# A change to a kernel

A Trainium2 kernel in Tile for eight cores. Each change is traced through the code before it is run; then its result is given, and at the end why.

## The inputs

From the reference program:

~~~python
D_MODEL = 2048
BATCH = 1
SEQ = 256
DEPTH = 1
CTX_LEN = 256
GRID_W = 64
N_BRANCH = 4
BRANCH_W = D_MODEL // N_BRANCH
GROUP_W = 128
N_GROUPS = BRANCH_W // GROUP_W
N_IN_SLICES = 8
IN_W = N_IN_SLICES * BRANCH_W
POOL_WINDOWS = (2, 4, 8, 16)
CHUNK = 128
CONV_W = 4
LRU_C = 8.0
NA_HEADS = N_GROUPS
NA_HEAD_DIM = GROUP_W
NA_WIN_R = 8
NA_WIN_C = 16
D_FF = -(-(8 * D_MODEL) // (3 * 256)) * 256
EPS = 1e-6
NEG_INF = -1e30
kernel_name = "hybrid_pool_sgu_rglru_natten_gated_merge"
_drawn_inputs = setup_float32
def setup_float32(seed: int = 0) -> dict:
    key = jax.random.key(0)
    ks = jax.random.split(key, 32)
    f32 = jnp.float32
    D = D_MODEL
    def nrm(k, shape, std):
        return jax.random.normal(k, shape, f32) * std
    a_c = jax.random.uniform(ks[21], (DEPTH, 2, BRANCH_W), f32, 0.9, 0.999)
    a_base = a_c ** (1.0 / LRU_C)
    return {
        "x": nrm(ks[0], (BATCH, SEQ, D), 1.0),
        "c": nrm(ks[1], (BATCH, D), 1.0),
        "ctx": nrm(ks[2], (BATCH, CTX_LEN, D), 1.0),
        "c_ctx": nrm(ks[3], (D,), 1.0),
        "w_mod": nrm(ks[4], (DEPTH, D, 6 * D), 0.5 * D ** -0.5),
        "b_mod": nrm(ks[5], (DEPTH, 6 * D), 0.02),
        "g_mix": 1.0 + nrm(ks[6], (DEPTH, D), 0.02),
        "g_ffn": 1.0 + nrm(ks[7], (DEPTH, D), 0.02),
        "g_final": 1.0 + nrm(ks[8], (D,), 0.02),
        "w_in": nrm(ks[9], (DEPTH, D, IN_W), D ** -0.5),
        "w_pool": nrm(ks[10], (DEPTH, N_GROUPS, GROUP_W, GROUP_W), GROUP_W ** -0.5),
        "pool_scale": 1.0 + nrm(ks[11], (DEPTH, BRANCH_W), 0.1),
        "gmlp_ln_g": 1.0 + nrm(ks[12], (DEPTH, BRANCH_W), 0.02),
        "w_sp": nrm(ks[13], (DEPTH, N_GROUPS, CHUNK, CHUNK), CHUNK ** -0.5),
        "b_sp": 1.0 + nrm(ks[14], (DEPTH, N_GROUPS, CHUNK), 0.1),
        "conv_w": nrm(ks[15], (DEPTH, CONV_W, BRANCH_W), CONV_W ** -0.5),
        "conv_b": nrm(ks[16], (DEPTH, BRANCH_W), 0.02),
        "w_rg": nrm(ks[17], (DEPTH, 2, N_GROUPS, GROUP_W, GROUP_W), GROUP_W ** -0.5),
        "b_rg": nrm(ks[18], (DEPTH, 2, BRANCH_W), 0.1),
        "w_ig": nrm(ks[19], (DEPTH, 2, N_GROUPS, GROUP_W, GROUP_W), GROUP_W ** -0.5),
        "b_ig": nrm(ks[20], (DEPTH, 2, BRANCH_W), 0.1),
        "lru_lam": jnp.log(a_base) - jnp.log1p(-a_base),
        "rpb": nrm(ks[22], (DEPTH, NA_HEADS, 2 * NA_WIN_R - 1, 2 * NA_WIN_C - 1), 0.1),
        "w_branch": nrm(ks[23], (DEPTH, N_BRANCH, BRANCH_W, D), BRANCH_W ** -0.5),
        "w_gate": nrm(ks[24], (DEPTH, D, N_BRANCH, D), D ** -0.5),
        "w_out": nrm(ks[25], (DEPTH, D, D), D ** -0.5),
        "w_ffn_gate": nrm(ks[26], (DEPTH, D, D_FF), D ** -0.5),
        "w_ffn_up": nrm(ks[27], (DEPTH, D, D_FF), D ** -0.5),
        "w_ffn_down": nrm(ks[28], (DEPTH, D_FF, D), D_FF ** -0.5),
    }
def setup_float32(seed=0):
    import zlib
    import numpy as np
    out = dict(_drawn_inputs(seed))
    spreads = {}
    factors = {'g_mix': 5.79,
     'g_ffn': 33.597,
     'g_final': 23.021,
     'pool_scale': 14.576,
     'gmlp_ln_g': 67.16,
     'b_sp': 14.015,
     'b_rg': 23.971,
     'b_ig': 20.673,
     'rpb': 200.0,
     'conv_b': 10.387}
    for name, (base, spread) in spreads.items():
        noise = np.random.default_rng([zlib.crc32(name.encode()), seed]).standard_normal(out[name].shape)
        drawn = base * np.exp(spread * noise) if base else spread * noise
        out[name] = __import__('jax').numpy.asarray(drawn.astype(out[name].dtype))
    for name, factor in factors.items():
        out[name] = (out[name] * factor).astype(out[name].dtype)
    return out
def setup_inputs():
    return {k: jnp.asarray(v).astype(jnp.bfloat16) for k, v in setup_float32(0).items()}
~~~

## The kernel

This version passes the check below. Parts that the changes do not touch are left out, as marked.

~~~python
from contextlib import ExitStack
from concourse import mybir
import concourse.bass as bass
AF = mybir.ActivationFunctionType
OP = mybir.AluOpType
BF = mybir.dt.bfloat16
F32 = mybir.dt.float32
ET = mybir.EngineType
AX = ("core_a", "core_b", "hbm")
GX = ("core_a", "core_b")
G8 = [list(range(8))]
EPS = 1e-6
NEG = -1e30
FB = 704
def input_shard_spec():
    return {
        "ctx": (None, AX, None),
        "w_gate": (None, None, None, AX),
        "w_branch": (None, None, None, AX),
        "w_out": (None, None, AX),
        "w_ffn_gate": (None, None, AX),
        "w_ffn_up": (None, None, AX),
# ... lines 23 to 37 left out
def kernel(tc, ins, outs):
    nc = tc.nc
    V, S, PE, PL, SP = nc.vector, nc.scalar, nc.tensor, nc.gpsimd, nc.sync
    es = ExitStack()
    with es:
        p1 = es.enter_context(tc.sbuf_pool(name="p1", bufs=1, reuse_waits="tile"))
        ring = es.enter_context(tc.sbuf_pool(name="ring", bufs=6))
        psp = es.enter_context(tc.psum_pool(name="psp", bufs=8))
        keep = late = fp = p1
        def bank(dt=F32):
            return psp.tile([128, 512] if dt == F32 else [128, 1024], dt, name="ps", tag="ps")
        hx = keep.tile([128, 8, 516], BF, name="hx")
        cx = keep.tile([128, 8, 512], BF, name="cx")
        m1g = keep.tile([128, 8, 4, 2], F32, name="m1g")
        m2g = keep.tile([128, 8, 4], F32, name="m2g")
        stg = keep.tile([128, 8, 4], F32, name="stg")
        ag = [keep.tile([128, 8, 6 + h, 128], BF, name=f"ag{h}") for h in range(2)]
        rx, rc = ag[0][:, :, 0:2, :].rearrange("p r a b -> p r (a b)"), ag[1][:, :, 5:7, :].rearrange("p r a b -> p r (a b)")
        yg = ag[1][:, :, 0:5, :].rearrange("p r a b -> p r (a b)")
        mgg = [hx[:, :, h * 256:h * 256 + 256].rearrange("p r (a b) -> p r a b", a=2) for h in range(2)]
        xg = [cx[:, :, h * 256:h * 256 + 256].rearrange("p r (a b) -> p r a b", a=2) for h in range(2)]
        fo0, fo = hx[:, :, 0:260], [cx[:, :, c * 130:c * 130 + 130] for c in range(2)]
        shared = [hx, cx, m1g, m2g, stg, *ag]
        cc = es.enter_context(tc.collective(replica_groups=G8, sems=21, shared_outs=[t[:] for t in shared]))
        incs = {}
        def send(i, dst, src, a2a=False):
            pat = "R p S f -> S p R f" if a2a else "R p f -> S p R f"
            if len(dst.shape) == 4:
                dst = dst.rearrange("p r a b -> p r (a b)")
            kw = {"rearrange": pat} if a2a else {"repeat": pat}
            incs[i] = (cc.remote_dma_broadcast_einops(dst, src, remote_sem=cc.sems[i], **kw), dst)
        def wait(i):
            inc, dst = incs[i]
            cc.wait_inc(cc.sems[i], inc, acquire=[dst])
# ... lines 72 to 75 left out
        xcn = ring.tile([128, 2, 2048], BF, name="rg", tag="rg")
        xc, xn = xcn[0:64, 0, :], xcn[0:64, 1, :]
        S.dma_start(out=xcn[32:64, 0, :], in_=ins["ctx"][0])
        vr1 = keep.tile([48, 128], BF, name="vr1")
        S.dma_start(out=vr1[0:16, :], in_=rows(ins["c"][0]))
        S.dma_start(out=vr1[16:32, :], in_=rows(ins["c_ctx"][:]))
        S.dma_start(out=vr1[32:48, :], in_=rows(ins["g_mix"][0]))
        ident = keep.tile([128, 128], BF, name="ident")
# ... lines 84 to 86 left out
        epst = keep.tile([128, 1], F32, name="epst")
        V.memset(epst[:], EPS)
        ones = keep.tile([128, 128], BF, name="ones")
        V.memset(ones[:], 1.0)
        tab = keep.tile([128, 3, 8], F32, name="tab")
# ... lines 92 to 96 left out
        cv = keep.tile([128, 3, 1], F32, name="cv")
        V.tensor_copy(cv[:], tab[:, :, bass.ds(pv, 1)])
        hw, hh, fl = cv[:, 0, :], cv[:, 1, :], cv[:, 2, :]
        vr2 = keep.tile([26, 128], BF, name="vr2")
        vr4 = keep.tile([8, 128], BF, name="vr4")
        vr3 = keep.tile([4, 128], BF, name="vr3")
        VC1 = keep.tile([128, 48], F32, name="VC1")
        VC2 = keep.tile([128, 38], F32, name="VC2")
        tiny = keep.tile([128, 2], F32, name="tiny")
        scr = keep.tile([1, 128], BF, name="scr")
        with tc.manual_schedule(engines={ET.PE, ET.SP, ET.Pool, ET.DVE, ET.Activation}):
            nthr = [0]
            def hold(ap):
                i = nthr[0]
                nthr[0] += 1
                SP.dma_start(out=scr[0:1, i * 2:i * 2 + 2], in_=ap[0:1, 0:2])
            hist = []
            def load(out, in_, probe, depth=3):
                if len(hist) >= depth and len(hist) % 2 == 0:
                    hold(hist[-depth])
                SP.dma_start(out=out, in_=in_)
                hist.append(probe)
            wgd = ins["w_gate"][0].rearrange("(k p) n c -> p k n c", p=128)
            gw = [ring.tile([128, 16, 256], BF, name="rg", tag="rg")]
# ... lines 121 to 125 left out
            for i in range(2):
                w = ring.tile([128, 8, 512], BF, name="rg", tag="rg")
# ... lines 128 to 134 left out
            T = st(1) * 1536 + st(2) * 512 + st(4) * 1536 + st(5) * 512 - st(7) * 1024
# ... lines 136 to 142 left out
            ss = keep.tile([64, 4], F32, name="ss")
            CUT = 1152
# ... lines 145 to 154 left out
            th32 = p1.tile([128, 32], F32, name="th32")
# ... lines 156 to 160 left out
            xs = p1.tile([128, 16, 32], BF, name="xs", tag="sel")
            cs_ = p1.tile([128, 16, 32], BF, name="cs_", tag="cs")
            V.tensor_copy(xs[:], pbv[:, :, 0, :])
            send(0, hx[:, :, 0:512], xs[:].rearrange("p a b -> p (a b)"))
            sc = keep.tile([128, 2, 16], BF, name="sc")
# ... lines 166 to 168 left out
            wf = p1.tile([128, 16, 2, FB], BF, name="wf")
            win_d = ins["w_in"][0].rearrange("(k p) c -> p k c", p=128)
            winw = wf[:].rearrange("p k u c -> p (k u c)")[:, 0:8192].rearrange("p (k c) -> p k c", k=16)
            def load_win(k0, k1):
                for c, off in ((0, offP), (256, offQ)):
                    SP.dma_start(out=winw[:, k0:k1, c:c + 256], in_=win_d[:, k0:k1, bass.ds(off, 256)])
            load_win(0, 4)
            m1 = p1.tile([128, 4, 2], F32, name="m1")
            negI = p1.tile([128, 128], BF, name="negI")
# ... lines 178 to 181 left out
            D = p1.tile([128, 2, 128], F32, name="D", tag="D")
            PL.iota(D[:], pattern=[[128, 2], [-1, 128]], base=0, channel_multiplier=1,
                    allow_small_or_imprecise_dtypes=True)
            tt = p1.tile([128, 128], F32, name="tt", tag="tt")
            PL.iota(tt[:], pattern=[[1, 128]], base=0, channel_multiplier=0, allow_small_or_imprecise_dtypes=True)
            zc = p1.tile([128, 2, 260], BF, name="zc", tag="zc")
# ... lines 188 to 206 left out
            xo = p1.tile([128, 2, 256], BF, name="xo", tag="lsum")
            SP.dma_start(out=xo[:], in_=ins["x"][0].rearrange("(t p) d -> p t d", p=128)[:, :, bass.ds(pd * 256, 256)])
            wpool = p1.tile([128, 128], BF, name="wpool")
            wsp = p1.tile([128, 128], BF, name="wsp")
            wrg = p1.tile([128, 128], BF, name="wrg")
            wig = p1.tile([128, 128], BF, name="wig")
            bspb = p1.tile([128, 128], BF, name="bspb")
            biasT = p1.tile([128, 4, 64], BF, name="biasT")
            def load256(view):
                w = ring.tile([128, 16, 256], BF, name="rg", tag="rg")
                for q in range(2):
                    load(w[:, q * 8:q * 8 + 8, :], view[:, q * 8:q * 8 + 8, :], w[0:1, q * 8, 0:16])
                return w
            wm = bank()
            for _ in range(7):
                PE.matmul(wm[:], ident[:], m1w[0][:, 0, :], start=True, stop=True)
            wait(0)
            wait(1)
            hT = p1.tile([128, 16, 256], BF, name="hT", tag="hT")
            cT = p1.tile([128, 16, 256], BF, name="cT", tag="cT")
            A1 = p1.tile([128, 2, 16], F32, name="A1")
            for s in range(2):
                V.scalar_tensor_tensor(A1[:, s, :].rearrange("p (a b) -> p a b", b=4), m1g[:, 4:8, :, s], 1.0,
                                       VC1[:, 32:48].rearrange("p (a b) -> p a b", b=4), op0=OP.add, op1=OP.mult)
            def modulate(s, ks):
                src, dst = ((hx, hT), (cx, cT))[s]
                for k in ks:
                    o_ = dst[:, k, :].rearrange("p (r t) -> p r t", r=8)
                    i_ = src[:, :, k * 32:k * 32 + 32]
                    bias = m1g[:, k // 4, k % 4, s:s + 1]
                    if k % 3 == 2 and (s == 0 or k > 8):
                        S.activation(o_, i_, AF.Identity, scale=A1[:, s, k:k + 1], bias=bias)
                    else:
                        V.tensor_scalar(o_, i_, A1[:, s, k:k + 1], bias, op0=OP.mult, op1=OP.add)
            modulate(0, range(16))
            S.copy(cs_[:], pbv[:, :, 1, :])
            send(2, cx[:], cs_[:].rearrange("p a b -> p (a b)"))
            wait(2)
            hold(cs_[0:1, 0, 0:16])
            SP.dma_start(out=gw[0][:, 8:16, :], in_=wgd[:, 8:16, 0, :])
# ... lines 247 to 252 left out
            hoff = p1.tile([128, 3], F32, name="hoff")
# ... lines 254 to 258 left out
            cnt = p1.tile([128, 128], F32, name="cnt", tag="cnt")
            rcn = p1.tile([128, 128], F32, name="rcn", tag="rcn")
            lo = p1.tile([128, 128], F32, name="lo", tag="lo")
# ... lines 262 to 265 left out
            bm = p1.tile([128, 2, 128], F32, name="bm", tag="bm")
            band = p1.tile([128, 2, 128], BF, name="band")
            be = p1.tile([128, 2, 128], F32, name="be", tag="be")
# ... lines 269 to 272 left out
            dg = p1.tile([128, 4, 128], BF, name="dg", tag="dg")
            for i in range(4):
                V.tensor_scalar(dg[:, i, :], ident[:], VC2[:, 24 + i:25 + i], None, op0=OP.mult)
            lk = p1.tile([128, 3], F32, name="lk")
# ... lines 277 to 286 left out
            sx = p1.tile([128, 2, 2, 2, 2, 128], BF, name="sx", tag="b4")
# ... lines 288 to 298 left out
            gw.append(ring.tile([128, 16, 256], BF, name="rg", tag="rg"))
# ... lines 300 to 306 left out
            st6 = p1.tile([128, 2, 6], F32, name="st6")
            mv = p1.tile([128, 2, 2], F32, name="mv")
# ... lines 309 to 320 left out
            gth = keep.tile([128, 2, 4, 256], BF, name="gth")
            gstate = [0, None]
            def fill(m):
                for _ in range(m):
                    i = gstate[0]
                    if i == 128:
                        return
                    n, cb, k = i // 32, i // 16 % 2, i % 16
                    if k == 0:
                        gstate[1] = bank()
                    PE.matmul(gstate[1][:, 0:256], gw[n][:, k, cb * 128:cb * 128 + 128], hT[:, k, :], start=k == 0, stop=k == 15)
                    if k == 15:
                        S.activation(gth[:, cb, n, :], gstate[1][:, 0:256], AF.Tanh, scale=0.5)
                    gstate[0] += 1
            wait(3)
            wait(15)
            bit = lambda e: nc.s_assert_within(e, 0, 3, skip_runtime_bounds_check_because="three times one bit of pid")
            g3 = bit((pv >> 2) * 3)
# ... lines 339 to 343 left out
            sel = p1.tile([128, 3, 2, 128], BF, name="sel", tag="sel")
            hv = p1.tile([128, 3, 128], BF, name="hv")
            uq = p1.tile([128, 256], BF, name="uq", tag="uq")
            cs = p1.tile([128, 3, 2, 128], BF, name="cs", tag="cs")
            stl = p1.tile([128, 2], F32, name="stl")
            sq = p1.tile([128, 2, 2, 2, 2, 128], BF, name="sq", tag="c4")
# ... lines 350 to 354 left out
            V.tensor_copy(sel[:].rearrange("p k t c -> p k (t c)"), rx[:, bass.ds(g3, 3), :])
            wait(5)
            hold(sq[0:1, 1, 1, 1, 1, 0:16])
            load(gw[2][:, 8:16, :], wgd[:, 8:16, 2, :], gw[2][0:1, 8, 0:16])
# ... lines 359 to 363 left out
            for i in range(2):
                w = ring.tile([128, 8, 512], BF, name="rg", tag="rg")
# ... lines 366 to 369 left out
            for i in range(2):
                S.copy(hv[:, i, :], rx[:, bass.ds(g0[2 * i], 1), bass.ds(hs, 128)].rearrange("p o c -> p (o c)"))
            S.copy(uq[:], rx[:, bass.ds(g0[1], 1), :].rearrange("p o c -> p (o c)"))
            S.activation(tiny[:, 1:2], epst[:], AF.Tanh)
            V.tensor_copy(stl[:], stg[:, 6, bass.ds(h2, 2)])
            V.tensor_scalar(hv[:, 2, :], rx[:, 6, bass.ds(hb, 128)], stl[:, 0:1], stl[:, 1:2], op0=OP.subtract, op1=OP.mult)
            kT = p1.tile([128, 512], BF, name="kT", tag="kT")
            qT = p1.tile([128, 128], BF, name="qT")
            zv = p1.tile([128, 512], BF, name="zv", tag="zv")
            wspT = p1.tile([128, 128], BF, name="wspT")
            uT = p1.tile([128, 128], BF, name="uT")
            gl = p1.tile([128, 256], BF, name="gl", tag="gl")
            glh = p1.tile([128, 2, 256], BF, name="glh")
            lg = p1.tile([128, 256], BF, name="lg", tag="lg")
            gq = p1.tile([128, 256], F32, name="gq")
            nmx = p1.tile([128, 3], F32, name="nmx")
            pr = p1.tile([128, 512], BF, name="pr", tag="pr")
            prT = p1.tile([128, 4, 128], BF, name="prT", tag="prT")
            ys = p1.tile([128, 640], BF, name="ys", tag="ys")
            sg = p1.tile([128, 128], F32, name="sg", tag="tt")
            po = p1.tile([128, 128], BF, name="po")
            lrA = p1.tile([128, 4, 512], F32, name="lrA", tag="cT")
            lrB = p1.tile([128, 4, 512], F32, name="lrB", tag="lrB")
            thr, thi, t2, aa = (lrA[:, i, :] for i in range(4))
            av, sqt, hf, hbk = (lrB[:, i, :] for i in range(4))
            X, C = slice(256, 512), slice(0, 256)
            def conv(s, w):
                for i in range(4):
                    PE.matmul(pz[:, w], dg[:, i, :], zc[:, s, i:i + 256], start=i == 0, stop=i == 3)
                S.activation(zv[:, w], pz[:, w], AF.Identity, bias=VC2[:, 28:29])
            def lru_gates(w):
                PE.matmul(pR[:, w], wrg[:], zv[:, w], start=True, stop=True)
                PE.matmul(pI[:, w], wig[:], zv[:, w], start=True, stop=True)
                S.activation(thr[:, w], pR[:, w], AF.Tanh, scale=0.5, bias=lk[:, 1:2])
                S.activation(av[:, w], thr[:, w], AF.Exp, scale=lk[:, 0:1], bias=lk[:, 0:1])
                S.activation(t2[:, w], thr[:, w], AF.Tanh, scale=lk[:, 0:1], bias=lk[:, 0:1])
                S.activation(thi[:, w], pI[:, w], AF.Tanh, scale=0.5, bias=lk[:, 2:3])
            def lru_v(w):
                V.tensor_tensor(aa[:, w], av[:, w], av[:, w], op=OP.mult)
                V.scalar_tensor_tensor(aa[:, w], aa[:, w], 1.0, t2[:, w], op0=OP.add, op1=OP.mult)
            fill(24)
            pz, pR, pI = bank(), bank(), bank()
            tX = bank(BF)
            for t in range(2):
                PE.transpose(tX[:, t * 128:t * 128 + 128], sel[:, 0, t, :], ident[:])
# ... lines 415 to 422 left out
            PE.transpose(tX[:, 896:1024], hv[:, 0, :], ident[:])
            tW = bank(BF)
            PE.transpose(tW[:, 0:128], wsp[:], ident[:])
            conv(1, X)
# ... lines 427 to 429 left out
            V.tensor_copy(uT[:], tX[:, 896:1024])
            V.tensor_copy(cs[:].rearrange("p k t c -> p k (t c)"), rc[:, bass.ds(g3, 3), :])
            fill(5)
            lru_gates(X)
            fill(1)
            tC = bank(BF)
            for t in range(2):
                PE.transpose(tC[:, t * 128:t * 128 + 128], cs[:, 0, t, :], ident[:])
            for t in range(2):
                PE.transpose(tC[:, 256 + t * 128:384 + t * 128], cs[:, 1, t, :], ident[:])
            V.tensor_tensor(gq[:], lg[:], lg[:], op=OP.mult)
            V.tensor_copy(zc[:, 0, 2:258], tC[:, 0:256])
            V.tensor_copy(kT[:, X], tC[:, 256:512])
            pG = bank()
            PE.matmul(pG[:, 0:128], hv[:, 2, :], wspT[:], start=True, stop=True)
            for t in range(2):
                PE.matmul(pG[:, 128:256], rx[:, 7, t * 128:t * 128 + 128], band[:, t, :], start=t == 0, stop=t == 1)
            conv(0, C)
            pS = bank()
            PE.matmul(pS[:], qT[:], kT[:], start=True, stop=False)
            PE.matmul(pS[:, 0:256], negI[:], biasT[:].rearrange("p j k -> p (j k)"), start=False, stop=True)
            fill(2)
            lru_v(X)
# ... lines 453 to 457 left out
            lru_v(C)
            S.activation(pr[:], pS[:], AF.Exp, bias=nmx[:, 0:1], accum_out=nmx[:, 1:2])
            S.activation(gq[:], gq[:], AF.Tanh, scale=0.7978845608028654)
            V.scalar_tensor_tensor(thi[:, C], thi[:, C], 1.0, zv[:, C], op0=OP.add, op1=OP.mult)
            for w in (C, X):
                S.activation(sqt[:, w], aa[:, w], AF.Sqrt, scale=-1.0)
            V.reciprocal(nmx[:, 2:3], nmx[:, 1:2])
            V.tensor_scalar(pr[:], pr[:], nmx[:, 2:3], None, op0=OP.mult)
# ... lines 466 to 469 left out
            fill(28)
            pP = bank(BF)
            for i in range(4):
                PE.transpose(pP[:, i * 128:i * 128 + 128], pr[:, i * 128:i * 128 + 128], ident[:])
            pY = bank()
            PE.matmul(pY[:, 128:256], wpool[:], po[:], start=True, stop=True)
            S.copy(prT[:].rearrange("p a b -> p (a b)"), pP[:, 0:512])
            S.activation(ys[:, 256:384], pY[:, 128:256], AF.Copy, scale=VC2[:, 32:33])
            V.scalar_tensor_tensor(thi[:, C], thi[:, C], 0.5, sqt[:, C], op0=OP.mult, op1=OP.mult)
            V.tensor_tensor_scan(hbk[:, 0:256][:, ::-1], av[:, 0:256][:, ::-1], thi[:, 0:256][:, ::-1], 0.0, op0=OP.mult, op1=OP.add)
# ... lines 480 to 484 left out
            for i in range(4):
                v_ = sel[:, 2, i, :] if i < 2 else cs[:, 2, i - 2, :]
                PE.matmul(pY[:, 0:128], v_, prT[:, i, :], start=i == 0, stop=i == 3)
            S.copy(ys[:, 0:128], pY[:, 0:128])
# ... lines 489 to 491 left out
            V.tensor_tensor(ys[:, 384:640], hf[:, X], hbk[:, X], op=OP.add)
            send(4, yg, ys[:])
            fgd = ins["w_ffn_gate"][0].rearrange("(k p) c -> p k c", p=128)
            fud = ins["w_ffn_up"][0].rearrange("(k p) c -> p k c", p=128)
            wfl = [(c, u, q) for c in ((0, 256), (256, 704)) for q in range(2) for u in range(2)]
            def load_wf(n, free=True):
                for _ in range(n):
                    (c0, c1), u, q = wfl.pop(0)
                    o_, i_ = wf[:, q * 8:q * 8 + 8, u, c0:c1], (fgd, fud)[u][:, q * 8:q * 8 + 8, c0:c1]
                    if free:
                        SP.dma_start(out=o_, in_=i_)
                    else:
                        load(o_, i_, wf[0:1, q * 8, u, c0:c0 + 16])
            hold(ys[0:1, 384:400])
            g1w = load256(wmod[:, :, bass.ds(pd * 256 + 4096, 256)])
            wo = load256(ins["w_out"][0].rearrange("(k p) c -> p k c", p=128))
            fill(128)
            xoT = keep.tile([128, 2, 256], BF, name="xoT")
            pb = bank(BF)
            for cb in range(2):
                for t in range(2):
                    PE.transpose(pb[:, cb * 256 + t * 128:cb * 256 + t * 128 + 128], xo[:, t, cb * 128:cb * 128 + 128], ident[:])
            S.copy(xoT[:].rearrange("p a b -> p (a b)"), pb[:, 0:512])
            lsum = p1.tile([128, 4, 256], BF, name="lsum", tag="lsum")
            ygv = yg.rearrange("p (g d) f -> p g d f", d=2)
            def merge(h):
                pmm = [bank(), bank()]
                for n in (0, 1, 3, 2):
                    for cb in range(2):
                        for g in range(4):
                            mov = {0: yg[:, 2 * g + h, 256:384], 1: yg[:, 2 * g + h, 128:256],
                                   3: yg[:, 2 * g + h, 0:128], 2: lsum[:, g, h * 128:h * 128 + 128]}[n]
                            PE.matmul(pmm[cb][:, n * 128:n * 128 + 128], wb[:, n * 4 + g, cb * 128:cb * 128 + 128], mov,
                                      start=g == 0, stop=g == 3)
                prod = p1.tile([128, 2, 4, 128], F32, name="prod", tag="b4")
                md = p1.tile([128, 2, 128], BF, name="md", tag=f"md{h}")
                for cb in range(2):
                    V.scalar_tensor_tensor(prod[:, cb], gth[:, cb, :, h * 128:h * 128 + 128], 1.0,
                                           pmm[cb][:].rearrange("p (n t) -> p n t", n=4), op0=OP.add, op1=OP.mult)
                V.tensor_tensor(prod[:, :, 0:2], prod[:, :, 0:2], prod[:, :, 2:4], op=OP.add)
                V.tensor_tensor(md[:], prod[:, :, 0], prod[:, :, 1], op=OP.add)
                send(6 + h, mgg[h], md[:].rearrange("p a b -> p (a b)"))
                hold(md[0:1, 0, 0:16])
                load_wf(1)
            wait(4)
            V.tensor_tensor(lsum[:], ygv[:, :, 0, 384:640], ygv[:, :, 1, 384:640], op=OP.add)
            merge(0)
            merge(1)
            pm2 = bank()
            for j in range(4):
                for k in range(16):
                    PE.matmul(pm2[:, j:j + 1], ssw[k // 8][:, k % 8, j * 128:j * 128 + 128], sc[:, 0, k:k + 1], start=k == 0, stop=k == 15)
            pv4 = bank(BF)
            PE.transpose(pv4[:, 0:8], vr4[:, :], ident[0:8, 0:8])
            V.tensor_copy(VC2[:, 16:24], pv4[:, 0:8])
            m2 = p1.tile([128, 4], F32, name="m2")
            V.scalar_tensor_tensor(m2[:], pm2[:, 0:4], 0.5, VC2[:, 16:20], op0=OP.mult, op1=OP.add)
            send(8, m2g[:], m2[:])
            pm1b = bank()
            for j in range(2):
                for k in range(16):
                    PE.matmul(pm1b[:, j:j + 1], g1w[:, k, j * 128:j * 128 + 128], sc[:, 0, k:k + 1], start=k == 0, stop=k == 15)
            gt1 = p1.tile([128, 2], F32, name="gt1")
            V.scalar_tensor_tensor(gt1[:], pm1b[:, 0:2], 0.5, VC2[:, 20:22], op0=OP.mult, op1=OP.add)
            V.tensor_scalar(gt1[:], gt1[:], 0.5, None, op0=OP.mult)
            xm = [p1.tile([128, 2, 128], BF, name=f"xm{h}") for h in range(2)]
            def outproj(h):
                pq = bank()
                for cb in range(2):
                    for kb in range(16):
                        PE.matmul(pq[:, cb * 128:cb * 128 + 128], wo[:, kb, cb * 128:cb * 128 + 128],
                                  mgg[h][:, kb // 2, kb % 2, :], start=kb == 0, stop=kb == 15)
                for cb in range(2):
                    V.scalar_tensor_tensor(xm[h][:, cb, :], pq[:, cb * 128:cb * 128 + 128], gt1[:, cb:cb + 1],
                                           xoT[:, cb, h * 128:h * 128 + 128], op0=OP.mult, op1=OP.add)
                send(9 + h, xg[h], xm[h][:].rearrange("p a b -> p (a b)"))
                hold(xm[h][0:1, 1, 0:16])
                load_wf(1)
            wait(6)
            wait(7)
            outproj(0)
            outproj(1)
            for i in (8, 9, 10):
                wait(i)
            m2f = m2g[:].rearrange("p a b -> p (a b)")
            A2 = p1.tile([128, 16], F32, name="A2")
            V.scalar_tensor_tensor(A2[:], m2f[:, 16:32], 1.0, VC2[:, 0:16], op0=OP.add, op1=OP.mult)
            load_wf(4, False)
            gfb = keep.tile([128, 256], BF, name="gfb")
            SP.dma_start(out=gfb[:], in_=ins["g_final"][bass.ds(pd * 256, 256)].partition_broadcast(128))
            wdt = [ring.tile([128, 16, 256], BF, name="rg", tag="rg") for _ in range(3)]
            wd5 = p1.tile([128, 4, 256], BF, name="wd5")
            fdd = ins["w_ffn_down"][0].rearrange("(r f) c -> r f c", f=FB)
            for r in range(8):
                i, o = divmod(r, 3)
                load(wdt[i][:, o * 5:o * 5 + 5, :], fdd[r, 0:640, :].rearrange("(j p) c -> p j c", p=128), wdt[i][0:1, o * 5, 0:16], 4)
            for e in range(2):
                SP.dma_start(out=wd5[e * 64:e * 64 + 64], in_=fdd[:, 640:704, :].rearrange("(r e) p c -> p r e c", e=2)[:, :, e, :])
            wft = p1.tile([128, 16, 2, 64], BF, name="wft", tag="hT")
            bgu = p1.tile([128, 12], F32, name="bgu")
            act = [p1.tile([128, 6, 128], BF, name=f"act{h}", tag=("lsum", "ys")[h]) for h in range(2)]
            xA = [p1.tile([128, 16, 130], BF, name=f"xA{h}", tag=t) for h, t in ((0, "lrB"), (1, "cT"))]
            rB = [p1.tile([128, 128], F32, name=f"rB{h}", tag=("tt", "cnt")[h]) for h in range(2)]
            sqr = [None, None]
            def ffn_in(h):
                V.tensor_copy(xA[h][:, :, 128:129], m2f[:, 0:16].unsqueeze(2))
                for k in range(16):
                    V.tensor_scalar(xA[h][:, k, 0:128], xg[h][:, k // 2, k % 2, :], A2[:, k:k + 1], None, op0=OP.mult)
                sqr[h] = p1.tile([128, 8, 256], BF, name="sqr", tag=("c4", "b4")[h])
                S.activation(sqr[h][:], xg[h].rearrange("p r a b -> p r (a b)"), AF.Square)
            pjk = {}
            def ffn_pair(j0, h, kh):
                if kh == 0:
                    for j in (j0, j0 + 1):
                        pjk[h, j] = bank()
                for k in range(kh * 8, kh * 8 + 8):
                    for j in (j0, j0 + 1):
                        for u in range(2):
                            PE.matmul(pjk[h, j][:, u * 256:u * 256 + 129], wf[:, k, u, j * 128:j * 128 + 128], xA[h][:, k, 0:129],
                                      start=k == 0 and u == 0, stop=k == 15 and u == 1)
            def row_scale(g):
                pr2 = bank()
                for k in range(16):
                    PE.matmul(pr2[:, 0:128], ones[:], sqr[g][:, k // 2, k % 2 * 128:k % 2 * 128 + 128], start=k == 0, stop=k == 15)
                S.activation(rB[g][:], pr2[:, 0:128], AF.Sqrt, scale=1.0 / 2048, bias=epst[:])
                V.reciprocal(rB[g][:], rB[g][:])
            def ffn_up(h, js):
                for j in js:
                    pp = pjk[h, j] if j < 4 else bank()
                    if j < 4:
                        pass
                    elif j < 5:
                        for u in range(2):
                            for k in range(16):
                                PE.matmul(pp[:, u * 256:u * 256 + 129], wf[:, k, u, j * 128:j * 128 + 128], xA[h][:, k, 0:129],
                                          start=k == 0, stop=k == 15)
                    else:
                        for k in range(16):
                            PE.matmul(pp[:, 0:129], wft[:, k].rearrange("p u c -> p (u c)"), xA[h][:, k, 0:129],
                                      start=k == 0, stop=k == 15)
                    t1 = p1.tile([128, 2, 128], F32, name="t1", tag=("D", "bm")[j % 2])
                    s1 = p1.tile([128, 128], F32, name="s1", tag=("rcn", "lo")[j % 2])
                    if j < 5:
                        ppv = pp[:].rearrange("p (u t) -> p u t", u=2)
                        if h == 0:
                            V.tensor_copy(bgu[:, 2 * j:2 * j + 2], ppv[:, :, 128])
                        V.tensor_tensor(t1[:], ppv[:, :, 0:128], rB[h][:].unsqueeze(1).broadcast_to([128, 2, 128]), op=OP.mult)
                        S.activation(s1[:], t1[:, 0], AF.Silu, bias=bgu[:, 2 * j:2 * j + 1])
                        V.scalar_tensor_tensor(act[h][:, j, :], t1[:, 1], bgu[:, 2 * j + 1:2 * j + 2], s1[:], op0=OP.add, op1=OP.mult)
                    else:
                        for u in range(2):
                            ps_ = slice(u * 64, u * 64 + 64)
                            if h == 0:
                                V.tensor_copy(bgu[0:64, 10 + u:11 + u], pp[ps_, 128:129])
                            V.tensor_tensor(t1[0:64, u], pp[ps_, 0:128], rB[h][ps_], op=OP.mult)
                        S.activation(s1[0:64], t1[0:64, 0], AF.Silu, bias=bgu[0:64, 10:11])
                        V.scalar_tensor_tensor(s1[0:64], t1[0:64, 1], bgu[0:64, 11:12], s1[0:64], op0=OP.add, op1=OP.mult)
                        V.tensor_scalar(act[h][0:64, 5, :], s1[0:64], hoff[0:64, 2:3], None, op0=OP.mult)
                        V.tensor_scalar(act[h][64:128, 5, :], s1[0:64], hh[0:64], None, op0=OP.mult)
            xmt, gtb = [], p1.tile([128, 256], F32, name="gtb", tag="zc")
            def residual_rows(h):
                pt = bank(BF)
                for cb in range(2):
                    PE.transpose(pt[:, cb * 128:cb * 128 + 128], xm[h][:, cb, :], ident[:])
                t = p1.tile([128, 256], BF, name="xmt", tag=("gl", "lg")[h])
                S.copy(t[:], pt[:, 0:256])
                xmt.append(t)
            ffn_in(0)
            ffn_in(1)
# ... lines 661 to 663 left out
            row_scale(1)
            def send_act(i, h, q):
                send(i, ag[h][:, :, q * 2:q * 2 + 2, :], act[h][:, q * 2:q * 2 + 2, :].rearrange("p a b -> p (a b)"))
                wait(i)
            def gt2_rows():
                pm3 = bank()
                for j in range(2):
                    for k in range(16):
                        PE.matmul(pm3[:, j:j + 1], g2w[:, k, j * 128:j * 128 + 128], sc[:, 0, k:k + 1], start=k == 0, stop=k == 15)
                g2c = p1.tile([128, 2], F32, name="g2c")
                gt2 = p1.tile([128, 2, 128], BF, name="gt2")
                V.scalar_tensor_tensor(g2c[:], pm3[:, 0:2], 0.5, VC2[:, 22:24], op0=OP.mult, op1=OP.add)
                V.tensor_copy(gt2[:], g2c[:].unsqueeze(2).broadcast_to([128, 2, 128]))
                return gt2
            for q in range(3):
                if q == 1:
                    ffn_pair(2, 0, 0)
                    ffn_pair(2, 1, 0)
                for h in range(2):
                    if q < 2:
                        ffn_pair(q * 2, h, 1)
                    ffn_up(h, range(q * 2, q * 2 + 2))
                    send_act((11, 12, 16, 17, 18, 19)[q * 2 + h], h, q)
                    if q == 0 and h == 1:
                        for u in range(2):
                            PL.tensor_copy(wft[:, :, u, :], wf[:, :, u, 640:704])
            hold(act[1][64:65, 5, 0:16])
            g2w = load256(wmod[:, :, bass.ds(pd * 256 + 10240, 256)])
            residual_rows(0)
            residual_rows(1)
            S.activation(tiny[:, 0:1], epst[:], AF.Sqrt)
            ob = ring.tile([128, 2, 8, 256], BF, name="rg", tag="rg")
            so = [p1.tile([128, 2, 130], BF, name=f"so{h}") for h in range(2)]
            sm = [p1.tile([128, 4], F32, name=f"sm{h}") for h in range(2)]
            tls = [None, None]
            def down_mm(h, cs):
                po_ = bank()
                o_ = po_[:, 0:cs.stop - cs.start]
                for r, j in [(r, j) for r in range(8) for j in range(4)] + [(r, 4) for r in range(8)]:
                    PE.matmul(o_, ag[h][:, r, j, :], wdt[r // 3][:, r % 3 * 5 + j, cs], start=r == 0 and j == 0, stop=False)
                for r in range(4):
                    PE.matmul(o_, tls[h][:, r, :], wd5[:, r, cs], start=False, stop=r == 3)
                return o_
            def tail_sum(h):
                tls[h] = p1.tile([128, 4, 128], BF, name="tl", tag=("pr", "prT")[h])
                agv = ag[h][:, :, 0:6, :].rearrange("p (r e) j t -> p r e j t", e=2)
                V.tensor_tensor(tls[h][:], agv[:, :, 0, 5, :], agv[:, :, 1, 5, :], op=OP.add)
            xn_ = [p1.tile([128, 256], F32, name="xn2", tag=("zv", "kT")[h]) for h in range(2)]
            jk_ = [p1.tile([128, 256], F32, name="jk", tag=("be", "dg")[h]) for h in range(2)]
            def finish_rows(h, c, po_, i):
                cs = slice(c * 128, c * 128 + 128)
                xn, jk = xn_[h][:, cs], jk_[h][:, cs]
                V.tensor_tensor(xn, po_, gtb[:, cs], op=OP.mult)
                V.tensor_tensor(xn, xn, xmt[h][:, cs], op=OP.add)
                S.activation(jk, xn, AF.Square, accum_out=sm[h][:, 2 + c:3 + c])
                V.tensor_tensor(so[h][:, c, 0:128], xn, gfb[:, cs], op=OP.mult)
                S.activation(so[h][:, c, 128:130], sm[h][:, 2 + c:3 + c].broadcast_to([128, 2]), AF.Copy, scale=0.5)
                if h == 1:
                    send(i, fo[c], so[h][:, c, :])
                    wait(i)
            def scale(h):
                f4 = fo0[:].rearrange("p r (c f) -> p r c f", c=2) if h == 0 else None
                parts = [f4[:, :, c, :] for c in range(2)] if h == 0 else fo
                for c in range(2):
                    V.tensor_reduce(sm[h][:, c:c + 1], parts[c][:, :, 128:130], axis=mybir.AxisListType.XY, op=OP.add)
                V.tensor_tensor(sm[h][:, 0:1], sm[h][:, 0:1], sm[h][:, 1:2], op=OP.add)
                S.activation(sm[h][:, 1:2], sm[h][:, 0:1], AF.Sqrt, scale=1.0 / 2048, bias=epst[:])
                V.reciprocal(sm[h][:, 1:2], sm[h][:, 1:2])
                obv = ob[:, h].rearrange("p r (c f) -> p r c f", c=2)
                for q in range(2):
                    rs_ = slice(q * 4, q * 4 + 4)
                    V.tensor_scalar(obv[:, rs_, 0, :], parts[0][:, rs_, 0:128], sm[h][:, 1:2], None, op0=OP.mult)
                    if q == 0:
                        V.tensor_scalar(obv[:, rs_, 1, :], parts[1][:, rs_, 0:128], sm[h][:, 1:2], None, op0=OP.mult)
                    else:
                        S.activation(obv[:, rs_, 1, :], parts[1][:, rs_, 0:128], AF.Copy, scale=sm[h][:, 1:2])
                    SP.dma_start(out=outs[0][0, h * 128:h * 128 + 128, q * 1024:q * 1024 + 1024], in_=ob[:, h, rs_, :].rearrange("p a b -> p (a b)"))
            tail_sum(0)
            pd0 = down_mm(0, slice(0, 256))
            tail_sum(1)
            pd1 = [down_mm(1, slice(0, 128))]
            gt2 = gt2_rows()
            pgt = bank()
            for cb in range(2):
                PE.matmul(pgt[:, cb * 128:cb * 128 + 128], gt2[:, cb, :], ident[:], start=True, stop=True)
            S.copy(gtb[:], pgt[:, 0:256])
            pd1.append(down_mm(1, slice(128, 256)))
            for c in range(2):
                finish_rows(0, c, pd0[:, c * 128:c * 128 + 128], 13)
            send(13, fo0[:], so[0][:].rearrange("p c f -> p (c f)"))
            wait(13)
            finish_rows(1, 0, pd1[0], 14)
            finish_rows(1, 1, pd1[1], 20)
            hold(so[1][0:1, 1, 128:130])
            scale(0)
            scale(1)
~~~

## The check

Each version is built for the chip and then run in the instruction-level simulator with its race detector on. The run must end, and the outputs must be finite and agree with the reference within bounds. A version can fail by a data race, a semaphore race, a deadlock, NaN or inf, wrong values, a read of memory that it has not written, or a refusal by the build. The simulator fills memory that was never written with NaN and refuses most reads of bytes that still belong to an earlier tile. Tile gives a tile its slot at its first write; tiles of one tag take their slots in the order in which the code first writes them, while other ready work may be reordered; a deadlock over slots is found when the kernel is built.

## Change 1, to the kernel above

~~~diff
--- before.py
+++ after.py
@@ -504,7 +504,10 @@
                         load(o_, i_, wf[0:1, q * 8, u, c0:c0 + 16])
             hold(ys[0:1, 384:400])
             g1w = load256(wmod[:, :, bass.ds(pd * 256 + 4096, 256)])
-            wo = load256(ins["w_out"][0].rearrange("(k p) c -> p k c", p=128))
+            wo = ring.tile([128, 16, 256], BF, name="rg", tag="rg")
+            def load_wo(q):
+                load(wo[:, q * 8:q * 8 + 8, :], ins["w_out"][0].rearrange("(k p) c -> p k c", p=128)[:, q * 8:q * 8 + 8, :], wo[0:1, q * 8, 0:16])
+            load_wo(0)
             fill(128)
             xoT = keep.tile([128, 2, 256], BF, name="xoT")
             pb = bank(BF)
@@ -531,12 +534,13 @@
                 V.tensor_tensor(prod[:, :, 0:2], prod[:, :, 0:2], prod[:, :, 2:4], op=OP.add)
                 V.tensor_tensor(md[:], prod[:, :, 0], prod[:, :, 1], op=OP.add)
                 send(6 + h, mgg[h], md[:].rearrange("p a b -> p (a b)"))
-                hold(md[0:1, 0, 0:16])
-                load_wf(1)
+                if h == 0:
+                    hold(md[0:1, 0, 0:16])
+                    load_wo(1)
+                    load_wf(1)
             wait(4)
             V.tensor_tensor(lsum[:], ygv[:, :, 0, 384:640], ygv[:, :, 1, 384:640], op=OP.add)
             merge(0)
-            merge(1)
             pm2 = bank()
             for j in range(4):
                 for k in range(16):
@@ -554,13 +558,15 @@
             gt1 = p1.tile([128, 2], F32, name="gt1")
             V.scalar_tensor_tensor(gt1[:], pm1b[:, 0:2], 0.5, VC2[:, 20:22], op0=OP.mult, op1=OP.add)
             V.tensor_scalar(gt1[:], gt1[:], 0.5, None, op0=OP.mult)
+            merge(1)
             xm = [p1.tile([128, 2, 128], BF, name=f"xm{h}") for h in range(2)]
             def outproj(h):
                 pq = bank()
-                for cb in range(2):
-                    for kb in range(16):
-                        PE.matmul(pq[:, cb * 128:cb * 128 + 128], wo[:, kb, cb * 128:cb * 128 + 128],
-                                  mgg[h][:, kb // 2, kb % 2, :], start=kb == 0, stop=kb == 15)
+                for q in range(2):
+                    for cb in range(2):
+                        for kb in range(q * 8, q * 8 + 8):
+                            PE.matmul(pq[:, cb * 128:cb * 128 + 128], wo[:, kb, cb * 128:cb * 128 + 128],
+                                      mgg[h][:, kb // 2, kb % 2, :], start=kb == 0 and cb == 0, stop=kb == 15 and cb == 1)
                 for cb in range(2):
                     V.scalar_tensor_tensor(xm[h][:, cb, :], pq[:, cb * 128:cb * 128 + 128], gt1[:, cb:cb + 1],
                                            xoT[:, cb, h * 128:h * 128 + 128], op0=OP.mult, op1=OP.add)
@@ -576,7 +582,7 @@
             m2f = m2g[:].rearrange("p a b -> p (a b)")
             A2 = p1.tile([128, 16], F32, name="A2")
             V.scalar_tensor_tensor(A2[:], m2f[:, 16:32], 1.0, VC2[:, 0:16], op0=OP.add, op1=OP.mult)
-            load_wf(4, False)
+            load_wf(5, False)
             gfb = keep.tile([128, 256], BF, name="gfb")
             SP.dma_start(out=gfb[:], in_=ins["g_final"][bass.ds(pd * 256, 256)].partition_broadcast(128))
             wdt = [ring.tile([128, 16, 256], BF, name="rg", tag="rg") for _ in range(3)]
@@ -604,9 +610,9 @@
                 if kh == 0:
                     for j in (j0, j0 + 1):
                         pjk[h, j] = bank()
-                for k in range(kh * 8, kh * 8 + 8):
-                    for j in (j0, j0 + 1):
-                        for u in range(2):
+                for u in range(2):
+                    for k in range(kh * 8, kh * 8 + 8):
+                        for j in (j0, j0 + 1):
                             PE.matmul(pjk[h, j][:, u * 256:u * 256 + 129], wf[:, k, u, j * 128:j * 128 + 128], xA[h][:, k, 0:129],
                                       start=k == 0 and u == 0, stop=k == 15 and u == 1)
             def row_scale(g):
@@ -684,11 +690,12 @@
                         ffn_pair(q * 2, h, 1)
                     ffn_up(h, range(q * 2, q * 2 + 2))
                     send_act((11, 12, 16, 17, 18, 19)[q * 2 + h], h, q)
+                    if q == 2 and h == 0:
+                        hold(act[0][64:65, 5, 0:16])
+                        g2w = load256(wmod[:, :, bass.ds(pd * 256 + 10240, 256)])
                     if q == 0 and h == 1:
                         for u in range(2):
                             PL.tensor_copy(wft[:, :, u, :], wf[:, :, u, 640:704])
-            hold(act[1][64:65, 5, 0:16])
-            g2w = load256(wmod[:, :, bass.ds(pd * 256 + 10240, 256)])
             residual_rows(0)
             residual_rows(1)
             S.activation(tiny[:, 0:1], epst[:], AF.Sqrt)
@@ -696,31 +703,41 @@
             so = [p1.tile([128, 2, 130], BF, name=f"so{h}") for h in range(2)]
             sm = [p1.tile([128, 4], F32, name=f"sm{h}") for h in range(2)]
             tls = [None, None]
-            def down_mm(h, cs):
-                po_ = bank()
-                o_ = po_[:, 0:cs.stop - cs.start]
-                for r, j in [(r, j) for r in range(8) for j in range(4)] + [(r, 4) for r in range(8)]:
-                    PE.matmul(o_, ag[h][:, r, j, :], wdt[r // 3][:, r % 3 * 5 + j, cs], start=r == 0 and j == 0, stop=False)
+            V.memset(so[0][:, 1, 128:130], 0.0)
+            def down_a(h, cs):
+                o_ = bank()[:, 0:cs.stop - cs.start]
+                for r in range(8):
+                    for j in range(4):
+                        PE.matmul(o_, ag[h][:, r, j, :], wdt[r // 3][:, r % 3 * 5 + j, cs], start=r == 0 and j == 0, stop=False)
+                return o_
+            def down_b(h, cs, o_):
+                for r in range(8):
+                    PE.matmul(o_, ag[h][:, r, 4, :], wdt[r // 3][:, r % 3 * 5 + 4, cs], start=False, stop=False)
                 for r in range(4):
                     PE.matmul(o_, tls[h][:, r, :], wd5[:, r, cs], start=False, stop=r == 3)
-                return o_
             def tail_sum(h):
                 tls[h] = p1.tile([128, 4, 128], BF, name="tl", tag=("pr", "prT")[h])
                 agv = ag[h][:, :, 0:6, :].rearrange("p (r e) j t -> p r e j t", e=2)
                 V.tensor_tensor(tls[h][:], agv[:, :, 0, 5, :], agv[:, :, 1, 5, :], op=OP.add)
             xn_ = [p1.tile([128, 256], F32, name="xn2", tag=("zv", "kT")[h]) for h in range(2)]
             jk_ = [p1.tile([128, 256], F32, name="jk", tag=("be", "dg")[h]) for h in range(2)]
-            def finish_rows(h, c, po_, i):
+            def finish_wide(po_):
+                xn, jk = xn_[0][:], jk_[0][:]
+                V.tensor_tensor(xn, po_, gtb[:], op=OP.mult)
+                V.tensor_tensor(xn, xn, xmt[0][:], op=OP.add)
+                S.activation(jk, xn, AF.Square, accum_out=sm[0][:, 2:3])
+                V.tensor_tensor(so[0][:, :, 0:128], xn.rearrange("p (c f) -> p c f", c=2), gfb[:].rearrange("p (c f) -> p c f", c=2), op=OP.mult)
+                S.activation(so[0][:, 0, 128:130], sm[0][:, 2:3].broadcast_to([128, 2]), AF.Copy, scale=0.5)
+            def finish_rows(c, po_, i):
                 cs = slice(c * 128, c * 128 + 128)
-                xn, jk = xn_[h][:, cs], jk_[h][:, cs]
+                xn, jk = xn_[1][:, cs], jk_[1][:, cs]
                 V.tensor_tensor(xn, po_, gtb[:, cs], op=OP.mult)
-                V.tensor_tensor(xn, xn, xmt[h][:, cs], op=OP.add)
-                S.activation(jk, xn, AF.Square, accum_out=sm[h][:, 2 + c:3 + c])
-                V.tensor_tensor(so[h][:, c, 0:128], xn, gfb[:, cs], op=OP.mult)
-                S.activation(so[h][:, c, 128:130], sm[h][:, 2 + c:3 + c].broadcast_to([128, 2]), AF.Copy, scale=0.5)
-                if h == 1:
-                    send(i, fo[c], so[h][:, c, :])
-                    wait(i)
+                V.tensor_tensor(xn, xn, xmt[1][:, cs], op=OP.add)
+                S.activation(jk, xn, AF.Square, accum_out=sm[1][:, 2 + c:3 + c])
+                V.tensor_tensor(so[1][:, c, 0:128], xn, gfb[:, cs], op=OP.mult)
+                S.activation(so[1][:, c, 128:130], sm[1][:, 2 + c:3 + c].broadcast_to([128, 2]), AF.Copy, scale=0.5)
+                send(i, fo[c], so[1][:, c, :])
+                wait(i)
             def scale(h):
                 f4 = fo0[:].rearrange("p r (c f) -> p r c f", c=2) if h == 0 else None
                 parts = [f4[:, :, c, :] for c in range(2)] if h == 0 else fo
@@ -738,22 +755,25 @@
                     else:
                         S.activation(obv[:, rs_, 1, :], parts[1][:, rs_, 0:128], AF.Copy, scale=sm[h][:, 1:2])
                     SP.dma_start(out=outs[0][0, h * 128:h * 128 + 128, q * 1024:q * 1024 + 1024], in_=ob[:, h, rs_, :].rearrange("p a b -> p (a b)"))
+            C0, C1 = slice(0, 128), slice(128, 256)
+            pd0 = down_a(0, slice(0, 256))
             tail_sum(0)
-            pd0 = down_mm(0, slice(0, 256))
-            tail_sum(1)
-            pd1 = [down_mm(1, slice(0, 128))]
+            down_b(0, slice(0, 256), pd0)
+            pd1 = [down_a(1, C0)]
             gt2 = gt2_rows()
             pgt = bank()
+            pd1.append(down_a(1, C1))
             for cb in range(2):
                 PE.matmul(pgt[:, cb * 128:cb * 128 + 128], gt2[:, cb, :], ident[:], start=True, stop=True)
             S.copy(gtb[:], pgt[:, 0:256])
-            pd1.append(down_mm(1, slice(128, 256)))
-            for c in range(2):
-                finish_rows(0, c, pd0[:, c * 128:c * 128 + 128], 13)
+            tail_sum(1)
+            down_b(1, C0, pd1[0])
+            down_b(1, C1, pd1[1])
+            finish_wide(pd0)
             send(13, fo0[:], so[0][:].rearrange("p c f -> p (c f)"))
             wait(13)
-            finish_rows(1, 0, pd1[0], 14)
-            finish_rows(1, 1, pd1[1], 20)
+            finish_rows(0, pd1[0], 14)
+            finish_rows(1, pd1[1], 20)
             hold(so[1][0:1, 1, 128:130])
             scale(0)
             scale(1)
~~~

### Trace

1. Hunks in diff order.
 - `wo` becomes an explicit ring tile, loaded in halves by `load_wo(q)`; half 0 goes before `fill(128)`.
 - `merge`: the hold and loads happen only for h=0, now with `load_wo(1)` added; `merge(1)` moves below `gt1`.
 - `outproj`: loop order q, cb, kb, with one start and one stop per bank.
 - `load_wf(4, False)` becomes `load_wf(5, False)`.
 - `ffn_pair`: loop order u, k, j.
 - `g2w` load moves into the q==2, h==0 trip, held on `act[0]`.
 - `down_mm` splits into `down_a` and `down_b`; half 0 uses `finish_wide` and a memset of `so[0][:, 1, 128:130]`; the tail calls are reordered.

2. Is `wo` fully written before `outproj` reads it? `load_wo(0)` writes `wo[:, 0:8, :]`, and `load_wo(1)` writes `wo[:, 8:16, :]` inside `merge(0)`. Both precede `outproj(0)` in code. The shard of `w_out` is 2048/8 = 256 columns, so each half is [128, 8, 256] on both sides. The ring position of `wo` is unchanged: after `g1w`, before `wdt`. PE work between the two halves (`fill`, the merge matmuls) reads nothing that SP issues later than `load_wo(1)`, so SP waiting on `hold(md[0:1, 0, 0:16])` closes no cycle.

3. Are all wf pieces loaded? `wfl` has 2·2·2 = 8 entries. The new count is 1 in `merge(0)`, 2 in `outproj`, 5 after, which is 8. The fourth piece of columns 0:256 moves into the last five, still before `ffn_in` and every `ffn_pair` in code. No `pop` meets an empty list.

4. Can `scr` overflow, with 128 columns at 2 per hold? One explicit hold (`md` for h=1) disappears; the `g2w` hold moves. `load` gains one call, so the loads from `load_wf` to `g2w` are 5+8+2 = 15 instead of 14. Holds at even `len(hist)` become 7 or 8 instead of 7. The net change is 0 or -1, so the passing total is not exceeded.

5. Could a shifted probe name a tile that lost its slot? The history near the end is g1w0, g1w1, wo0, wo1, five wf, eight wdt, two g2w. The earliest `load_wf` probe is at -3, `wo0`, before any `wdt` write. The first `wdt` loads use -4, which are wf pieces, then `wdt` itself; `g2w` reaches back only to `wdt`. All are still held and written.

6. Does the later `merge(1)` upset sends? The send order becomes 6, 8, 7, each on its own semaphore through `incs[i]`; waits stay 6, 7, 8, 9, 10. `send(8)` needs only `m2`, from `ssw`, `sc`, `vr4` and `VC2`, none from `merge(1)`. Across cores, `ag[1]` overlays `yg`, which `merge(1)` reads. A peer sends 12 into it only after its waits 7, 9 and 10, and `send(7)` here follows `md` of `merge(1)`. The yg reads are therefore finished before that write.

7. Banks around the move: `pmm` twice, `pm2`, `pv4`, `pm1b`, `pmm` twice, `pq`. Each is read in V's code order before its slot is needed eight tiles later. `prod`, tag `b4`, is reused after the first merge's last V read. `gt1` is written before `outproj`.

8. Is `outproj` right with one start? The trip q=0, cb=0, kb=0 starts and clears the bank's bits. At q=0, cb=1, kb=0, start is False on columns 128:256, whose bits are clear, so it overwrites; the Trainium skill's PSUM page states this rule for groups in disjoint columns. Then q=1 adds kb 8..15 to both halves. The final stop falls at cb=1, kb=15, and the skill gives stop no effect on bits. Sums hold all 16 terms. V reads `pq` after the last PE write.

9. `ffn_pair`: at kh=0, u=0, k=0 each of the two banks is started once. Then u=1, k=0 writes columns 256:385 with clear bits and overwrites. For kh=1, u=0 runs k=8..15 and then u=1 does the same, both adding. No later start touches these banks. All 16 k terms reach each u.

10. `g2w`: `act[0][64:128, 5, :]` is written by `ffn_up(0, ...)` for j=5, just before the new hold reads row 64. The ring tile after the three `wdt` is still `g2w`, then `ob`; the six tiles before `g2w` include `wo` and `g1w`, while older holders have ended by `outproj`. `g2w` is bound before `gt2_rows` runs.

11. Down projection, half 0: 8·4 matmuls in `down_a` with one start, then 8 for j=4 and 4 tail ones, the same 44 terms as before. `tail_sum(0)` is called before `down_b(0, ...)`, and `tail_sum(1)` before both half-1 `down_b` calls. `ag` rows j=4 and 5 come from sends 18 and 19, each waited on in `send_act`.

12. Live banks in the tail: `pd0`, `pd1[0]`, `pm3`, `pd1[1]`, `pgt`, five of eight. `pgt` is created before `pd1[1]` but written after it; slots come at first write, so this is harmless. Groups sit in separate banks, so the interleaved starts clear nothing of one another. `gtb` is copied before `finish_wide`.

13. `finish_wide`: `po_` is [128, 256] in PSUM and the only PSUM input; `xn`, `gtb` and `xmt[0]` match it. `xn_[0]` takes 256·4 = 1024 bytes in tag `zv`, the size of `zv`; `jk_[0]` is 1024 bytes as `be` is.

14. Does `send(13)` carry unwritten bytes or a wrong norm? Columns 0:128 of both c are written by V, `so[0][:, 0, 128:130]` by S, and `so[0][:, 1, 128:130]` by the memset. In `scale(0)`, c=0 sums 8 ranks of 2·0.5·full, and c=1 sums zeros; the total matches the former two-part sum, apart from bf16 rounding. `sm[0][:, 3]` is now unwritten, but nothing reads it. `finish_rows(c, po_, i)` is called with 14 and 20, matching `fo[0]` and `fo[1]`.

15. Lines 661 to 663 and the ring tiles near 300 are left out; no printed change rests on their content beyond the order already there. No fault stands. The riskiest new access is the half-bank overwrite in `outproj` with start False, closed by `start=kb == 0 and cb == 0` preceding it. For the sent statistics, `V.memset(so[0][:, 1, 128:130], 0.0)` closes the gap. The forecast is a pass.

Verdict before the run: it passes the check (chance of passing: 88 in 100).

### Result

The version passed the check.

## Why change 1 passed

A near version read memory that it had not written, or went out of bounds:

~~~text
concourse.bass_interp.WorkerFailure: Worker process crashed during simulation: 1 (exit code 1), 2 (exit code 1), 3 (exit code 1), 4 (exit code 1), 5 (exit code 1), 6 (exit code 1), 7 (exit code 1), 8 (exit code 1)
Worker 1 raised RuntimeError: Attempt to read data for sbuf tensor wf_213 (id: 35) accessed memory that's partially uninitialized
(The other workers' errors are in this exception's `raised`, and on stderr.)
~~~

From that version to this one:

~~~diff
--- before.py
+++ after.py
@@ -583,5 +583,5 @@
             A2 = p1.tile([128, 16], F32, name="A2")
             V.scalar_tensor_tensor(A2[:], m2f[:, 16:32], 1.0, VC2[:, 0:16], op0=OP.add, op1=OP.mult)
-            load_wf(4, False)
+            load_wf(5, False)
             gfb = keep.tile([128, 256], BF, name="gfb")
             SP.dma_start(out=gfb[:], in_=ins["g_final"][bass.ds(pd * 256, 256)].partition_broadcast(128))
~~~

The place most easily broken is the count of `w_ffn_gate`/`w_ffn_up` pieces loaded into `wf`. `wfl` holds 2·2·2 = 8 entries, popped one per `load_wf` trip. The change takes `load_wf(1)` out of `merge(1)` by putting it under `if h == 0:`. That leaves one in `merge(0)`, two in `outproj`, and the final call. With `load_wf(5, False)` the total is 1+2+5 = 8; with the near version's `load_wf(4, False)` it is 7.

The entry left over would be the last: columns 256:704, q = 1, u = 1, that is `wf[:, 8:16, 1, 256:704]`. No other printed write covers it: `winw` ends at element 8192 of each partition of `wf`, and k = 8 begins at 8·2·704 = 11264. Its first reader in the order of the printed code is `PL.tensor_copy(wft[:, :, u, :], wf[:, :, u, 640:704])` with u = 1, in the trip q == 0, h == 1; the `PE.matmul` on `wf[:, k, u, ...]` with k from 8, u = 1 and j = 2 or 3 comes in the trips of q == 1. The message names `wf_213` as "partially uninitialized", not the instruction. The two versions differ only in that one argument, and `load_wf(5, False)` passes. The deciding rule comes from the message: bytes of a tile never written may as a rule not be read by a copy or a matmul in the simulator.

On a chip. No chip run of this version is shown, and a pass in the simulator leaves that open.

The trace in hindsight. Step 3 decided it: "1 in `merge(0)`, 2 in `outproj`, 5 after, which is 8", and the near run shows what 7 does.

Step 3's "The fourth piece of columns 0:256 moves into the last five" is true. Pops run in order: `merge(0)` takes the first piece and `outproj` the second and third, so the fourth is the first of the five. Step 11's "the same 44 terms" recounts as 8·4 + 8 + 4 = 44.

Step 4 starts from an unprinted `len(hist)`, but its "7 or 8" covers both parities. Steps 10 and 15 lean on left-out ring tiles and lines; the pass settles those doubts for the simulator.

To carry over. When a change puts a load helper that pops from a list under a condition, recount the calls against the list's length and check that the last entry is still loaded before its readers.
